# A change to a kernel

A Trainium2 kernel in raw Bass. Each change is traced through the code before it is run; then its result is given, and at the end why.

## The inputs

From the reference program:

~~~python
D_MODEL = 1024
BATCH = 1
SEQ = 256
DEPTH = 4
DEC_BATCH = 8
DEC_SEQ = 1
PAST_LEN = 256
PAGE_SIZE = 128
N_MIXERS = 3
N_RET_LAYERS = (DEPTH + 2) // 3
N_POOL_LAYERS = (DEPTH + 1) // 3
N_ATT_LAYERS = DEPTH // 3
RET_HEADS = 4
RET_DK = D_MODEL // RET_HEADS
RET_DV = 2 * D_MODEL // RET_HEADS
RET_CHUNK = 128
RET_IN = 2 * RET_HEADS * RET_DK + 2 * RET_HEADS * RET_DV
POOL_WINDOWS = (2, 4, 8, 16)
POOL_GROUPS = len(POOL_WINDOWS)
POOL_GW = D_MODEL // POOL_GROUPS
POOL_PREV = max(POOL_WINDOWS) - 1
ATT_GROUPS = ((128, 1), (512, 4), (2048, 16))
ATT_HEADS = 16
ATT_DH = D_MODEL // ATT_HEADS
ATT_IN = len(ATT_GROUPS) * 3 * ATT_HEADS * ATT_DH
FFN_HIDDEN = ((8 * D_MODEL + 3 * 256 - 1) // (3 * 256)) * 256
NORM_EPS = 1e-6
GN_EPS = 1e-5
NEG_INF = -1e30
kernel_name = 'hybrid_retention_pool_dilated_decoder_step'
_drawn_inputs = setup_inputs
def setup_inputs(seed: int = 0) -> dict:
    key = jax.random.key(seed)
    ks = jax.random.split(key, 16)
    d = D_MODEL
    def nrm(k, shape, scale=1.0):
        return jax.random.normal(k, shape, jnp.float32) * scale
    wb = [min(w, PAST_LEN) for (w, _) in ATT_GROUPS]
    return {
        'x_prompt': nrm(ks[0], (BATCH, SEQ, d)),
        'x_sample': nrm(ks[1], (DEC_BATCH, DEC_SEQ, d)),
        'state_ret': nrm(ks[2], (N_RET_LAYERS, DEC_BATCH, RET_HEADS, RET_DK, RET_DV)),
        'state_pool': nrm(ks[3], (N_POOL_LAYERS, DEC_BATCH, POOL_PREV, d)),
        'cache_kv_g0': nrm(ks[4], (N_ATT_LAYERS, DEC_BATCH, wb[0], 2, ATT_HEADS, ATT_DH)),
        'cache_kv_g1': nrm(ks[5], (N_ATT_LAYERS, DEC_BATCH, wb[1], 2, ATT_HEADS, ATT_DH)),
        'cache_kv_g2': nrm(ks[6], (N_ATT_LAYERS, DEC_BATCH, wb[2], 2, ATT_HEADS, ATT_DH)),
        'norm_gains': 1.0 + nrm(ks[7], (DEPTH, 4, d), 0.05),
        'w_in_ret': nrm(ks[8], (N_RET_LAYERS, d, RET_IN), d ** -0.5),
        'w_out_ret': nrm(ks[9], (N_RET_LAYERS, RET_HEADS * RET_DV, d), (RET_HEADS * RET_DV) ** -0.5),
        'w_grp_pool': nrm(ks[10], (N_POOL_LAYERS, POOL_GROUPS, POOL_GW, POOL_GW), POOL_GW ** -0.5),
        'scale_pool': 1.0 + nrm(ks[11], (N_POOL_LAYERS, d), 0.1),
        'w_in_attn': nrm(ks[12], (N_ATT_LAYERS, d, ATT_IN), d ** -0.5),
        'w_out_attn': nrm(ks[13], (N_ATT_LAYERS, d, d), d ** -0.5),
        'w_ffn_in': nrm(ks[14], (DEPTH, d, 2 * FFN_HIDDEN), d ** -0.5),
        'w_ffn_out': nrm(ks[15], (DEPTH, FFN_HIDDEN, d), FFN_HIDDEN ** -0.5),
    }
def setup_inputs(seed=0):
    import zlib
    import numpy as np
    out = dict(_drawn_inputs(seed))
    spreads = {}
    factors = {}
    for name, (base, spread) in spreads.items():
        noise = np.random.default_rng([zlib.crc32(name.encode()), seed]).standard_normal(out[name].shape)
        drawn = base * np.exp(spread * noise) if base else spread * noise
        out[name] = __import__('jax').numpy.asarray(drawn.astype(out[name].dtype))
    for name, factor in factors.items():
        out[name] = (out[name] * factor).astype(out[name].dtype)
    return out
~~~

## The kernel

This version passes the check below. Parts that the changes do not touch are left out, as marked.

~~~python
from contextlib import ExitStack
import numpy as np
import concourse.bass as bass
from concourse import mybir
F32 = mybir.dt.float32
F32R = mybir.dt.float32r
ALU = mybir.AluOpType
ACT = mybir.ActivationFunctionType
AX = mybir.AxisListType
P = 128
D = 1024
SEQ = 256
DECB = 8
T = SEQ + DECB
KD = D // P
# ... lines 16 to 18 left out
RH, RDK, RDV = 4, 256, 512
AH, ADH = 16, 64
# ... lines 21 to 25 left out
UC = 256
# ... lines 27 to 34 left out
def shape_tables():
# ... lines 36 to 56 left out
    att = np.zeros((P, ATT_TAB), np.float32)
    at = 0
    for c in range(2):
        for g, (w, dil) in enumerate(GROUPS):
# ... lines 61 to 65 left out
            at += (c + 1) * P
    for h in range(AH):
        att[:, at + h] = -s[0, h] * (P - n)
    b_new = np.full((P, AH), -1e30)
# ... lines 70 to 80 stand in the diff
     y_prompt, y_sample, ret_p, ret_s, pool_p, pool_s, kv0_p, kv0_s, kv1_p, kv1_s, kv2_p, kv2_s) = io
    caches, kv_p, kv_s = (cache0, cache1, cache2), (kv0_p, kv1_p, kv2_p), (kv0_s, kv1_s, kv2_s)
# ... lines 83 to 85 left out
    where = {}
    for sub in range(N_SUB):
# ... lines 88 to 124 left out
    for sub in range(N_SUB):
        end = where[sub + 1, "in"] if sub + 1 < N_SUB else NU
        whole = sub % 2 == 0 and sub // 2 % 3 == 0
        after = sub % 2 == 1 and sub // 2 % 3 == 0
# ... lines 129 to 131 left out
    pair_at = {}
    npair = 0
    for sub in range(N_SUB):
# ... lines 135 to 148 left out
    with ctx:
        def sb(name, shape, dt=F32, stack=ctx):
            return stack.enter_context(nc.sbuf_tensor(name, shape, dt))
        def sem(name):
            return ctx.enter_context(nc.semaphore(name))
        acc = ctx.enter_context(nc.psum_tensor("acc", [P, 4, 512], F32))
        mix = ctx.enter_context(nc.psum_tensor("mix", [P, 4, 512], F32))
# ... lines 156 to 160 left out
        sq = sb("sq", [P, KD, T])
        g_hi = sb("g_hi", [P, KD, T], F32R)
        g_lo = sb("g_lo", [P, KD, T], F32R)
# ... lines 164 to 166 left out
        rstd_post = sb("rstd_post", [P, T])
        rstd_pre = sb("rstd_pre", [P, T])
        ident, ones = tbase[:, 0:P], tbase[:, P:2 * P]
# ... lines 170 to 205 left out
        with ExitStack() as s:
            tatt = sb("tatt", [P, ATT_TAB], F32, s)
            aq = sb("aq", [P, 2, 3, 2, T], F32, s)
# ... lines 209 to 225 stand in the diff
        DT = tret[:, 0:RH * P].rearrange("p (h n) -> p h n", h=RH)
        XI = tret[:, RH * P:2 * RH * P].rearrange("p (h n) -> p h n", h=RH)
# ... lines 228 to 230 left out
        gT = sq[:, :, :].rearrange("p (r v) t -> p r v t", r=2)
        gstd, k_row = std, rstd_post[0:DECB, 0:RDK]
# ... lines 233 to 239 stand in the diff
        hi_split, lo_by_dve, lo_by_pool = sem("hi_split"), sem("lo_by_dve"), sem("lo_by_pool")
        unit_done, acc_read = sem("unit_done"), sem("acc_read")
# ... lines 242 to 244 left out
        ao_hi_ready, ao_lo_ready = sem("ao_hi_ready"), sem("ao_lo_ready")
# ... lines 246 to 269 left out
        prev_turned, prevT_ready, xn_ready, xn_turned, pout_ready, pool_stored = (
            sem("prev_turned"), sem("prevT_ready"), sem("xn_ready"), sem("xn_turned"), sem("pout_ready"),
# ... lines 272 to 278 stand in the diff
        srow_stored = [sem(f"srow_stored{i}") for i in range(2)]
# ... lines 280 to 285 stand in the diff
                        sem("dpv_read"))
# ... lines 287 to 298 left out
        def _(act):
            A = nc.scalar.activation
            def hi(u):
                if u >= NU:
                    return
                act.wait_ge(raw_landed[u % RAW], 16 * (u // RAW + 1))
                if u >= SPL:
                    act.wait_ge(unit_done, u - SPL + 1)
                A(w_hi[:, u % SPL, 0:size[u]], raw[:, u % RAW, 0:size[u]], ACT.Copy).then_inc(hi_split, 1)
            def pre_norm(sub):
                kind = 0 if sub % 2 == 0 else 2
# ... lines 310 to 463 left out
            def pool_mixer(sub):
                u0 = where[sub, "out"]
# ... lines 466 to 476 left out
                act.dma_start(pool_s[0, :, PREV - 1, :], pout[0:DECB, 1, :]).then_inc(pool_stored, 16)
                for g in range(4):
                    act.wait_ge(z_ready, g + 1)
                    A(g_hi[:, 2 * g:2 * g + 2, :], zf[:, g % 2], ACT.Copy).then_inc(z_hi_ready, 1)
                for p in range(4):
                    hi(u0 + p + 2)
                    post_square(sub, p)
# ... lines 484 to 503 stand in the diff
                    par = quad % 2
                    act.wait_ge(row_turned, n + 1)
                    dst = avrow[:, par, g] if kv else akrow
                    if kv == 0 and krows[0]:
                        act.wait_ge(kv_stored, 16 * krows[0])
                    if quad >= 2 and n % 6 == 0:
                        act.wait_ge(row_stored[par], 16 * 3 * (quad // 2))
                    if quad and n % 6 == 0:
                        act.wait_ge(srow_stored[1 - par], 16 * 6 * ((quad + 1) // 2))
                        act.wait_ge(new_in[1 - par], 16 * 6 * ((quad + 1) // 2))
                    A(dst, mix[:, 2, :].rearrange("p (c k) -> p c k", c=2), ACT.Copy)
                    A(srow[:, g, kv, :], mix[0:DECB, 3, 0:UC], ACT.Copy).then_inc(row_evac, 1)
                    act.wait_ge(row_evac, n + 1)
                    cols = slice(quad * UC, (quad + 1) * UC)
                    out = kv_p[g][0, 0].rearrange("w t h e -> w t (h e)")[:, kv, cols]
                    if g == 0:
                        src = dst[:, 1, :]
                    else:
                        out, src = out.rearrange("(c p) n -> p c n", p=P), dst
                    act.dma_start(out, src).then_inc(row_stored[par] if kv else kv_stored, 16)
                    if kv == 0:
                        krows[0] += 1
                    sout = kv_s[g][0, :, 0].rearrange("b t h e -> b t (h e)")[:, kv, cols]
                    act.dma_start(sout, srow[:, g, kv, :]).then_inc(srow_stored[par], 16)
                def exps(i):
# ... lines 529 to 583 stand in the diff
                for par in range(2):
                    act.wait_ge(row_stored[par], 16 * 6)
                    act.wait_ge(srow_stored[par], 16 * 12)
# ... lines 587 to 597 left out
            for j in range(6):
                act.wait_ge(fin_turned, j + 1)
                half = slice((j % 2) * 512, (j % 2) * 512 + 512)
                if j < 4:
                    A(rows_out[:, j // 2, half], mix[:, j, :], ACT.Copy).then_inc(fin_ready, 1)
# ... lines 603 to 609 left out
        def _(dve):
            TT, TS, STT = nc.vector.tensor_tensor, nc.vector.tensor_scalar, nc.vector.scalar_tensor_tensor
# ... lines 612 to 616 left out
            def link(ins):
                dve.wait_ge(dve_step, mark(ins))
            def wide(ap, n):
                return ap.unsqueeze(1).broadcast_to([ap.shape[0], n, ap.shape[-1]])
            def lo(u):
                if u >= NU or on_pool[u]:
                    return
                dve.wait_ge(hi_split, u + 1)
                TT(w_lo[:, u % SPL, 0:size[u]], raw[:, u % RAW, 0:size[u]],
                   w_hi[:, u % SPL, 0:size[u]].bitcast(F32), ALU.subtract).then_inc(lo_by_dve, 1)
            def pair_bank(pair):
                return acc[:, 2 * (pair % 2):2 * (pair % 2) + 2, 0:T]
# ... lines 629 to 792 left out
            def pool_mixer(sub):
# ... lines 794 to 805 left out
                for g, w in enumerate(WINDOWS):
                    pair = xn[:, 2 * g:2 * g + 2, :]
                    link(nc.vector.tensor_copy(pad[:, 0, :, 16:], pair[:, :, 0:SEQ]))
                    for lev in range(g + 1):
                        sh, src, dst = 2 ** lev, pad[:, lev % 2], pad[:, 1 - lev % 2, :, 16:]
                        if lev == g:
                            dst = wsum[:, :, 0:SEQ]
# ... lines 813 to 819 left out
                    TT(zf[:, g % 2], wsum[:], pair, ALU.subtract).then_inc(z_ready, 1)
                for p in range(4):
# ... lines 822 to 828 stand in the diff
                    a = 64 * (hh % 2)
# ... lines 830 to 911 stand in the diff
            for sub in range(N_SUB):
# ... lines 913 to 923 left out
        def _(pool):
            TT = nc.gpsimd.tensor_tensor
            def lo(u):
                if u >= NU or not on_pool[u]:
                    return
                pool.wait_ge(hi_split, u + 1)
                TT(w_lo[:, u % SPL, 0:size[u]], raw[:, u % RAW, 0:size[u]],
                   w_hi[:, u % SPL, 0:size[u]].bitcast(F32), ALU.subtract).then_inc(lo_by_pool, 1)
            def ret_mixer(sub):
                r = ret_subs.index(sub)
                u0 = where[sub, "in"]
# ... lines 935 to 952 left out
            def ffn(sub):
                lay = sub // 2
                u0 = where[sub, "in"]
                for j in range(KF // 2):
                    lo(u0 + 2 * j + 2)
                    pool.wait_ge(h_hi_ready, (KF // 2) * lay + j + 1)
                    TT(h_lo[:, 2 * j:2 * j + 2, :], hid[:, j % 2], h_hi[:, 2 * j:2 * j + 2, :].bitcast(F32),
                       ALU.subtract).then_inc(h_lo_ready, 1)
# ... lines 961 to 964 left out
            for sub in range(N_SUB):
                if sub % 2:
                    ffn(sub)
                elif sub == POOL_SUB:
                    pool.wait_ge(unit_done, where[sub, "in"])
                    nc.gpsimd.memset(pad[:], 0.0).then_inc(pad_zeroed, 1)
                    for g in range(4):
                        pool.wait_ge(z_hi_ready, g + 1)
                        TT(g_lo[:, 2 * g:2 * g + 2, :], zf[:, g % 2], g_hi[:, 2 * g:2 * g + 2, :].bitcast(F32),
                           ALU.subtract).then_inc(z_lo_ready, 1)
                    for p in range(4):
                        lo(where[sub, "out"] + p + 2)
# ... lines 977 to 984 stand in the diff
                    for p in range(4):
                        lo(where[sub, "out"] + p + 2)
# ... lines 987 to 989 left out
        def _(pe):
            MM, TR = nc.tensor.matmul, nc.tensor.transpose
            def proj(u, pair, x_hi, x_lo, ks, first=True, last=True, ready=None, at=0,
                     done=True, between=()):
                between = dict(enumerate(between))
# ... lines 995 to 998 left out
                if first and pair >= 2:
                    pe.wait_ge(acc_read, pair - 1)
# ... lines 1001 to 1020 left out
            def g_ready(sub):
                def wait(k):
                    pe.wait_ge(g_lo_ready, gbase(sub) + k + 1)
                return wait
# ... lines 1025 to 1030 left out
            def pre_stat(sub):
                column_sums([(sq[:, 0, :], (pre_summed, sub + 1)), (sq[:, 1, :], None)], stat)
# ... lines 1033 to 1064 left out
                def query(n):
                    g, b = 32 * r + n, n % 8
                    pe.wait_ge(st_updated, g + 1)
                    for vt in range(4):
                        for kt in range(2):
                            ins = MM(mix[:, 0, vt * 8 + b:vt * 8 + b + 1],
                                     st_out[:, g % 2, kt, vt * P:(vt + 1) * P],
                                     rq[:, (n // 8) % 2, kt, SEQ + b:SEQ + b + 1], start=(kt == 0), stop=(kt == 1))
                    ins.then_inc(qs_done, 1)
# ... lines 1074 to 1177 left out
            def ffn(sub):
                lay = sub // 2
                u0, uo = where[sub, "in"], where[sub, "out"]
                p0, po = pair_at[sub, "in"], pair_at[sub, "out"]
# ... lines 1182 to 1190 left out
            def pool_mixer(sub):
# ... lines 1192 to 1200 left out
                for bank in range(4):
                    for k in range(4):
                        a, b = (SEQ - PREV, SEQ) if bank < 2 else (SEQ, T)
                        ins = TR(mix[0:b - a, bank, k * P:(k + 1) * P], xn[:, 4 * (bank % 2) + k, a:b], ident)
                    ins.then_inc(xn_turned, 1)
                for g in range(4):
                    pe.wait_ge(z_lo_ready, g + 1)
# ... lines 1208 to 1222 stand in the diff
                        ins = TR(mix[0:DECB, 3, t * P:(t + 1) * P], src[:, t, SEQ:T], ident)
                    ins.then_inc(row_turned, 1)
                    turned[0] += 1
                def values(i):
                    quad, hh, c = i // 8, i % 8 // 2, i % 2
                    pe.wait_ge(pt_ready, i + 1)
                    if i:
                        pe.wait_ge(pv_read, i)
                    pe.wait_ge(row_evac, 6 * (quad + 1))
                    t = hh // 2
                    blocks = [(g, kb) for g in range(3) for kb in range(c + 1)]
                    for n, (g, kb) in enumerate(blocks):
                        ins = MM(mix[:, 1, 2 * P:3 * P], avrow[:, quad % 2, g, kb, t * P:(t + 1) * P],
                                 pT[:, n * P:(n + 1) * P], start=(n == 0), stop=(n == len(blocks) - 1))
                    ins.then_inc(pv_done, 1)
                def turn_probs(i):
                    n = 3 * (i % 2 + 1)
                    pe.wait_ge(p_ready, i + 1)
                    if i:
                        pe.wait_ge(pt_ready, i)
# ... lines 1243 to 1327 stand in the diff
                elif sub == POOL_SUB:
                    pool_mixer(sub)
                elif sub == ATT_SUB:
# ... lines 1331 to 1364 left out
~~~

## The check

Each version is built for the chip and then run in the instruction-level simulator with its race detector on. The run must end, and the outputs must be finite and agree with the reference within bounds. A version can fail by a data race, a semaphore race, a deadlock, NaN or inf, wrong values, a read of memory that it has not written, or a refusal by the build. The simulator fills memory that was never written with NaN and refuses most reads of bytes that still belong to an earlier tile.

## Change 1, to the kernel above

~~~diff
--- before.py
+++ after.py
@@ -70,11 +70,16 @@
     for h in range(AH):
         b_new[0:64, h] = -s[1, h] * 4.0 * (64 - n[0:64])
         b_new[64:80, h] = -s[2, h] * 16.0 * (16 - n[0:16])
-        b_new[96:99, h] = 0.0
+        b_new[list(NEW_ROW), h] = 0.0
     att[:, at + AH:at + 2 * AH] = b_new
+    at += 2 * AH
+    for b in range(DECB):
+        for j, g in enumerate((1, 1, 1, 1, 2, 2, 0, 1)):
+            att[[DECB * g + b, 32 + DECB * g + b], at + 8 * b + j] = 1.0
     return base, ret, pool, att
 RET_TAB = 2 * RH * P + RH + DECB
-ATT_TAB = 3 * P + 6 * P + 2 * AH
+NEW_ROW = (96, 112, 80)
+ATT_TAB = 3 * P + 6 * P + 2 * AH + 8 * DECB
 def trunk(nc, io):
     (x_prompt, x_sample, state_ret, state_pool, cache0, cache1, cache2, gains_d, w_in_ret, w_out_ret,
      w_grp, scale_pool, w_in_attn, w_out_attn, w_ffn_in, w_ffn_out, t_base, t_ret, t_pool, t_att,
@@ -209,17 +214,13 @@
             ak = sb("ak", [P, 2, 3, 2, T], F32, s)
             avrow = sb("avrow", [P, 2, 3, 2, UC], F32, s)
             srow = sb("srow", [DECB, 3, 2, UC], F32, s)
-            sc = sb("sc", [P, 2, 6 * P], F32, s)
+            sc0 = sb("sc0", [P, 3 * P], F32, s)
+            sc1 = sb("sc1", [P, 6 * P], F32, s)
             pT = sb("pT", [P, 6 * P], F32, s)
-            nmax = sb("nmax", [P, 2], F32, s)
-            lsum = sb("lsum", [P, 2], F32, s)
-            rl = sb("rl", [P, 2], F32, s)
             kc = sb("kc", [P, DECB, 2, UC], F32, s)
             vc = sb("vc", [P, DECB, 2, UC], F32, s)
-            dS = sb("dS", [P, 2, DECB, 4], F32, s)
-            dP = sb("dP", [32, 227], F32, s)
-            dPT = sb("dPT", [P, 2, 32], F32, s)
-            dst = sb("dst", [32, 4], F32, s)
+            qs = sb("qs", [P, UC], F32R, s)
+            qsel = sb("qsel", [P, 2, P], F32R, s)
         with ExitStack() as s:
             rows_out = sb("rows_out", [P, 2, D], F32, s)
             srows_out = sb("srows_out", [DECB, D], F32, s)
@@ -233,7 +234,19 @@
         av = sq[:, 0:2, :]
         akrow = sq[:, 4:6, 0:UC]
         dprod = sq[:, 2:4, 0:UC]
+        dP, dst = sq[0:32, 6, 0:UC], sq[0:32, 7, 2 * P:2 * P + 4]
+        dS = sq[:, 7, 0:64].rearrange("p (x b h) -> p x b h", x=2, b=DECB)
+        dPT = sq[:, 7, 64:128].rearrange("p (x n) -> p x n", x=2)
+        nmax, lsum, rl = rstd_post[:, 0:2], rstd_post[:, 2:4], rstd_post[:, 4:6]
+        qstage = sq[:, 7, 132:180].rearrange("p (t r) -> p t r", t=2)
+        sc = (sc0, sc1)
         TB = (tatt[:, 0:3 * P], tatt[:, 3 * P:9 * P])
+        def round_at(n):
+            m = n - 8
+            return 8 * (m // 9) + m % 9 if m >= 0 and m % 9 < 8 else None
+        def scores_in(i):
+            wide_bank = mix[:, 2:4, :] if i <= 24 else acc[:, 2 * (i % 2):2 * (i % 2) + 2, :]
+            return wide_bank.rearrange("p b n -> p (b n)")
         dbias = tatt[:, 9 * P:9 * P + 2 * AH].rearrange("p (x h) -> p x h", x=2)
         in_x, in_tab = sem("in_x"), sem("in_tab")
         raw_landed = [sem(f"raw_landed{i}") for i in range(RAW)]
@@ -272,7 +285,7 @@
             sem("pool_stored"))
         z_ready, z_hi_ready, z_lo_ready, pad_zeroed = (
             sem("z_ready"), sem("z_hi_ready"), sem("z_lo_ready"), sem("pad_zeroed"))
-        tab_att, cache_zeroed, cache_in = sem("tab_att"), sem("cache_zeroed"), sem("cache_in")
+        tab_att, cache_zeroed, kc_in, vc_in = sem("tab_att"), sem("cache_zeroed"), sem("kc_in"), sem("vc_in")
         row_turned, row_evac, kv_stored = sem("row_turned"), sem("row_evac"), sem("kv_stored")
         new_in = [sem(f"new_in{i}") for i in range(2)]
         row_stored = [sem(f"row_stored{i}") for i in range(2)]
@@ -280,6 +293,8 @@
         sc_done, sc_biased, max_ready, p_exp, rl_ready, p_ready = (
             sem("sc_done"), sem("sc_biased"), sem("max_ready"), sem("p_exp"), sem("rl_ready"), sem("p_ready"))
         pt_done, pt_ready, pv_done, pv_read = sem("pt_done"), sem("pt_ready"), sem("pv_done"), sem("pv_read")
+        qr_turned, qs_hi, qs_ready, qsel_ready = sem("qr_turned"), sem("qs_hi"), sem("qs_ready"), sem("qsel_ready")
+        q_staged = sem("q_staged")
         qb_done, qb_read, ds_ready, ds_turned, dmax_ready, dp_exp, dp_ready, dpt_done, dpt_ready, dpv_done, \
             dpv_read = (sem("qb_done"), sem("qb_read"), sem("ds_ready"), sem("ds_turned"), sem("dmax_ready"),
                         sem("dp_exp"), sem("dp_ready"), sem("dpt_done"), sem("dpt_ready"), sem("dpv_done"),
@@ -484,20 +499,20 @@
                 act.wait_ge(pool_stored, 48)
                 post_std(sub)
             def att_mixer(sub):
-                u0, p0 = where[sub, "in"], pair_at[sub, "in"]
-                act.wait_ge(cache_zeroed, 1)
+                u0, p0, uo = where[sub, "in"], pair_at[sub, "in"], where[sub, "out"]
+                act.wait_ge(cache_zeroed, 2)
                 act.dma_start(tatt[:], t_att).then_inc(tab_att, 16)
-                def caches_in(quad):
-                    for kv, buf in ((0, kc), (1, vc)):
-                        cols = slice(quad * UC, (quad + 1) * UC)
-                        def view(c):
-                            return c[0].rearrange("b w t h e -> w b t (h e)")[:, :, kv, cols]
-                        act.dma_start(buf[:, :, 0, :], view(cache0)).then_inc(cache_in, 16)
-                        v1 = cache1[0].rearrange("b (w s) t h e -> w b s t (h e)", s=4)[:, :, 0, kv, cols]
-                        act.dma_start(buf[0:64, :, 1, :], v1).then_inc(cache_in, 16)
-                        v2 = cache2[0].rearrange("b (w s) t h e -> w b s t (h e)", s=16)[:, :, 0, kv, cols]
-                        act.dma_start(buf[64:80, :, 1, :], v2).then_inc(cache_in, 16)
-                caches_in(0)
+                def cache_part(quad, kv):
+                    buf, landed = ((kc, kc_in), (vc, vc_in))[kv]
+                    cols = slice(quad * UC, (quad + 1) * UC)
+                    v0 = cache0[0].rearrange("b w t h e -> w b t (h e)")[:, :, kv, cols]
+                    act.dma_start(buf[:, :, 0, :], v0).then_inc(landed, 16)
+                    v1 = cache1[0].rearrange("b (w s) t h e -> w b s t (h e)", s=4)[:, :, 0, kv, cols]
+                    act.dma_start(buf[0:64, :, 1, :], v1).then_inc(landed, 16)
+                    v2 = cache2[0].rearrange("b (w s) t h e -> w b s t (h e)", s=16)[:, :, 0, kv, cols]
+                    act.dma_start(buf[64:80, :, 1, :], v2).then_inc(landed, 16)
+                cache_part(0, 0)
+                cache_part(0, 1)
                 krows = [0]
                 def row_out(n):
                     quad, g, kv = n // 6, n // 2 % 3, n % 2
@@ -529,55 +544,77 @@
                     c = i % 2
                     n = 3 * P * (c + 1)
                     act.wait_ge(max_ready, i + 1)
-                    A(sc[:, i % 2, 0:n], sc[:, i % 2, 0:n], ACT.Exp, bias=nmax[:, i % 2:i % 2 + 1],
+                    A(sc[i % 2][:, 0:n], sc[i % 2][:, 0:n], ACT.Exp, bias=nmax[:, i % 2:i % 2 + 1],
                       accum_out=lsum[:, i % 2:i % 2 + 1]).then_inc(p_exp, 1)
                     act.wait_ge(rl_ready, i + 1)
-                    A(sc[:, i % 2, 0:n], sc[:, i % 2, 0:n], ACT.Copy, scale=rl[:, i % 2:i % 2 + 1])\
+                    A(sc[i % 2][:, 0:n], sc[i % 2][:, 0:n], ACT.Copy, scale=rl[:, i % 2:i % 2 + 1])\
                         .then_inc(p_ready, 1)
                 def turned_out(i):
                     n = 3 * P * (i % 2 + 1)
                     act.wait_ge(pt_done, i + 1)
                     A(pT[:, 0:n], mix[:, 0:2, :].rearrange("p b n -> p (b n)")[:, 0:n], ACT.Copy)\
                         .then_inc(pt_ready, 1)
-                def decode(quad):
-                    act.wait_ge(dmax_ready, quad + 1)
-                    A(dP[:], mix[0:32, 2, 0:227], ACT.Exp, bias=dst[:, 0:1], accum_out=dst[:, 1:2])\
-                        .then_inc(dp_exp, 1)
+                def decode(quad, s):
+                    if s == 0:
+                        act.wait_ge(qr_turned, quad + 1)
+                        A(qs[0:3 * DECB, :], mix[0:3 * DECB, 2, 0:UC], ACT.Copy).then_inc(qs_hi, 1)
+                    if s <= 3:
+                        act.wait_ge(tab_att, 16)
+                        if quad or s:
+                            act.wait_ge(qb_done, 8 * quad + 2 * s)
+                        at = 9 * P + 2 * AH + 16 * s
+                        A(qsel[:].rearrange("p b (j r) -> p (b j) r", j=8),
+                          tatt[:, at:at + 16].unsqueeze(2).broadcast_to([P, 16, 16]), ACT.Copy).then_inc(qsel_ready, 1)
+                    if s == 5:
+                        act.wait_ge(dmax_ready, quad + 1)
+                        A(dP, mix[0:32, 2, 0:2 * P], ACT.Exp, bias=dst[:, 0:1], accum_out=dst[:, 1:2])\
+                            .then_inc(dp_exp, 1)
+                        if quad < 3:
+                            act.wait_ge(qb_read, 8 * quad + 8)
+                            cache_part(quad + 1, 0)
                 def new_rows(quad):
                     act.wait_ge(row_evac, 6 * (quad + 1))
+                    if quad:
+                        act.wait_ge(dpv_read, 2 * quad)
+                        cache_part(quad, 1)
                     for g in range(3):
                         for kv, buf in ((0, kc), (1, vc)):
-                            act.dma_start(buf[96 + g:97 + g, :, 1, :], srow[:, g, kv, :])\
+                            act.dma_start(buf[NEW_ROW[g]:NEW_ROW[g] + 1, :, 1, :], srow[:, g, kv, :])\
                                 .then_inc(new_in[quad % 2], 16)
-                for quad in range(5):
-                    for s in range(9):
-                        if quad == 4 and s > 8:
-                            break
-                        n = 9 * quad + s
-                        if quad < 4:
-                            hi(u0 + n + 2)
-                        prev_slot = n - 1
-                        if 0 <= prev_slot < 36 and prev_slot % 3:
-                            row_out(2 * (prev_slot // 3) + prev_slot % 3 - 1)
-                        if quad and s == 0:
-                            new_rows(quad - 1)
-                        if quad:
-                            if 1 <= s:
-                                turned_out(8 * (quad - 1) + s - 1)
-                            if s < 8:
-                                exps(8 * (quad - 1) + s)
-                            else:
-                                decode(quad - 1)
-                                if quad < 4:
-                                    act.wait_ge(dpv_read, quad)
-                                    caches_in(quad)
+                def ao_hi(k):
+                    A(g_hi[:, k, :], y[:, k, :], ACT.Copy).then_inc(ao_hi_ready, 1)
+                for n in range(36):
+                    quad, s = n // 9, n % 9
+                    hi(u0 + n + 2)
+                    if quad:
+                        decode(quad - 1, s)
+                    if n and (n - 1) % 3:
+                        row_out(2 * ((n - 1) // 3) + (n - 1) % 3 - 1)
+                    if quad and s == 0:
+                        new_rows(quad - 1)
+                    if round_at(n - 1) is not None:
+                        turned_out(round_at(n - 1))
+                    if round_at(n) is not None:
+                        exps(round_at(n))
+                row_out(23)
+                new_rows(3)
+                decode(3, 0)
+                for i in range(24, 32):
+                    if i < 31:
+                        exps(i + 1)
+                    turned_out(i)
+                    if i == 24:
+                        act.wait_ge(unit_done, u0 + 36)
+                        act.wait_ge(pv_read, 24)
+                        act.wait_ge(dpv_read, 6)
+                    if i < 30:
+                        ao_hi(i - 24)
+                    decode(3, i - 23)
                 act.wait_ge(kv_stored, 16 * 12)
-                for k in range(KD):
-                    if k == 0:
-                        act.wait_ge(pv_read, 32)
-                        act.wait_ge(dpv_read, 4)
-                    A(g_hi[:, k, :], y[:, k, :], ACT.Copy).then_inc(ao_hi_ready, 1)
-                uo = where[sub, "out"]
+                act.wait_ge(pv_read, 32)
+                act.wait_ge(dpv_read, 8)
+                for k in (6, 7):
+                    ao_hi(k)
                 for p in range(4):
                     hi(uo + p + 2)
                     post_square(sub, p)
@@ -822,7 +859,7 @@
                     lo(u0 + p + 2)
                     post_evac(sub, p, u0 + p)
             def att_mixer(sub):
-                u0, p0 = where[sub, "in"], pair_at[sub, "in"]
+                u0, p0, uo = where[sub, "in"], pair_at[sub, "in"], where[sub, "out"]
                 s_first = slopes()[0]
                 def pv_evac(i):
                     quad, hh, c = i // 8, i % 8 // 2, i % 2
@@ -830,82 +867,101 @@
                     dve.wait_ge(pv_done, i + 1)
                     nc.vector.tensor_copy(y[a:a + 64, 2 * quad + hh // 2, c * P:(c + 1) * P],
                                           mix[a:a + 64, 1, 2 * P:3 * P]).then_inc(pv_read, 1)
-                def scores(i):
+                def biased(i):
                     quad, hh, c = i // 8, i % 8 // 2, i % 2
                     n = 3 * P * (c + 1)
                     if i == 0:
                         dve.wait_ge(tab_att, 16)
                     dve.wait_ge(sc_done, i + 1)
-                    STT(sc[:, i % 2, 0:n], TB[c], -float(s_first[4 * quad + hh]),
-                        mix[:, 2:4, :].rearrange("p b n -> p (b n)")[:, 0:n], ALU.mult, ALU.add)\
-                        .then_inc(sc_biased, 1)
+                    STT(sc[i % 2][:, 0:n], TB[c], -float(s_first[4 * quad + hh]), scores_in(i)[:, 0:n],
+                        ALU.mult, ALU.add).then_inc(sc_biased, 1)
                     dve.wait_ge(sc_biased, i + 1)
-                    nc.vector.tensor_reduce(nmax[:, i % 2:i % 2 + 1], sc[:, i % 2, 0:n], AX.X, ALU.max,
+                    nc.vector.tensor_reduce(nmax[:, i % 2:i % 2 + 1], sc[i % 2][:, 0:n], AX.X, ALU.max,
                                             negate=True).then_inc(max_ready, 1)
+                def inverse(i):
                     dve.wait_ge(p_exp, i + 1)
                     nc.vector.reciprocal(rl[:, i % 2:i % 2 + 1], lsum[:, i % 2:i % 2 + 1]).then_inc(rl_ready, 1)
-                def decode(q):
-                    dve.wait_ge(cache_in, 16 * 6 * (q + 1))
-                    dve.wait_ge(new_in[q % 2], 16 * 6 * (q // 2 + 1))
-                    for b in range(DECB):
-                        dve.wait_ge(qb_done, 8 * q + b + 1)
-                        TT(dprod[:, 0, :], kc[:, b, 0, :], mix[:, 2 + b % 2, 0:UC], ALU.mult)
-                        TT(dprod[0:99, 1, :], kc[0:99, b, 1, :], mix[0:99, 2 + b % 2, UC:2 * UC], ALU.mult)\
-                            .then_inc(qb_read, 1)
-                        dve.wait_ge(qb_read, 8 * q + b + 1)
-                        nc.vector.tensor_reduce(dS[:, 0, b, :], dprod[:, 0, :].rearrange("p (h e) -> p h e", h=4),
-                                                AX.X, ALU.add)
-                        ins = nc.vector.tensor_reduce(dS[0:99, 1, b, :],
-                                                      dprod[0:99, 1, :].rearrange("p (h e) -> p h e", h=4),
-                                                      AX.X, ALU.add)
-                        link(ins)
-                    TT(dS[:, 0], dS[:, 0], wide(dbias[:, 0, 4 * q:4 * q + 4], DECB), ALU.add)
-                    TT(dS[0:99, 1], dS[0:99, 1], wide(dbias[0:99, 1, 4 * q:4 * q + 4], DECB), ALU.add)\
-                        .then_inc(ds_ready, 1)
-                    dve.wait_ge(ds_turned, q + 1)
-                    nc.vector.tensor_reduce(dst[:, 0:1], mix[0:32, 2, 0:227], AX.X, ALU.max, negate=True)\
-                        .then_inc(dmax_ready, 1)
-                    dve.wait_ge(dp_exp, q + 1)
-                    link(nc.vector.reciprocal(dst[:, 2:3], dst[:, 1:2]))
-                    TS(dP[:], dP[:], dst[:, 2:3], None, ALU.mult).then_inc(dp_ready, 1)
-                    dve.wait_ge(dpt_done, q + 1)
-                    nc.vector.tensor_copy(dPT[:, 0, :], mix[:, 3, 0:32])
-                    nc.vector.tensor_copy(dPT[0:99, 1, :], mix[0:99, 3, 32:64]).then_inc(dpt_ready, 1)
-                    dve.wait_ge(dpv_done, q + 1)
-                    for t in range(2):
+                def decode(q, s):
+                    if s == 0:
+                        dve.wait_ge(qs_hi, q + 1)
+                        TT(qs[32:32 + 3 * DECB, :], mix[0:3 * DECB, 2, 0:UC], qs[0:3 * DECB, :].bitcast(F32),
+                           ALU.subtract).then_inc(qs_ready, 1)
+                    if s == 1:
+                        dve.wait_ge(kc_in, 16 * 3 * (q + 1))
+                        dve.wait_ge(new_in[q % 2], 16 * 6 * (q // 2 + 1))
+                    if 1 <= s <= 4:
+                        for b in (2 * s - 2, 2 * s - 1):
+                            dve.wait_ge(qb_done, 8 * q + b + 1)
+                            TT(dprod, kc[:, b], mix[:, 2 + b % 2, :].rearrange("p (x n) -> p x n", x=2), ALU.mult)\
+                                .then_inc(qb_read, 1)
+                            dve.wait_ge(qb_read, 8 * q + b + 1)
+                            link(nc.vector.tensor_reduce(dS[:, :, b, :],
+                                                         dprod.rearrange("p x (h e) -> p x h e", h=4),
+                                                         AX.X, ALU.add))
+                    if s == 4:
+                        TT(dS, dS, dbias[:, :, 4 * q:4 * q + 4].unsqueeze(2).broadcast_to([P, 2, DECB, 4]),
+                           ALU.add).then_inc(ds_ready, 1)
+                    if s == 5:
+                        dve.wait_ge(ds_turned, q + 1)
+                        nc.vector.tensor_reduce(dst[:, 0:1], mix[0:32, 2, 0:2 * P], AX.X, ALU.max, negate=True)\
+                            .then_inc(dmax_ready, 1)
+                        dve.wait_ge(dp_exp, q + 1)
+                        link(nc.vector.reciprocal(dst[:, 2:3], dst[:, 1:2]))
+                        TS(dP, dP, dst[:, 2:3], None, ALU.mult).then_inc(dp_ready, 1)
+                    if s == 6:
+                        dve.wait_ge(vc_in, 16 * 3 * (q + 1))
+                        dve.wait_ge(dpt_done, q + 1)
+                        nc.vector.tensor_copy(sq[:, 7, 64:128], mix[:, 3, 2 * P:2 * P + 64])\
+                            .then_inc(dpt_ready, 1)
+                    if s >= 7:
+                        t = s - 7
+                        dve.wait_ge(dpv_done, 2 * q + t + 1)
                         for half in range(2):
                             a = 64 * half
-                            src = mix[a:a + 64, 2, 32 * t:32 * t + 32].rearrange("p (b h) -> p b h", h=4)
+                            src = mix[a:a + 64, 3, 320 + 32 * t:352 + 32 * t].rearrange("p (b h) -> p b h", h=4)
                             ins = nc.vector.tensor_copy(y[a:a + 64, 2 * q + t, SEQ:T], src[:, :, 2 * t + half])
-                    ins.then_inc(dpv_read, 1)
-                for quad in range(5):
-                    for s in range(9):
-                        n = 9 * quad + s
-                        if quad < 4:
-                            lo(u0 + n + 2)
-                            par, g, kind = quad % 2, s // 3, s % 3
-                            dve.wait_ge(unit_done, u0 + n + 1)
-                            if kind == 0:
-                                STT(aq[:, par, g], pair_bank(p0 + n), ADH ** -0.5, wide(rstd_pre[:], 2),
-                                    ALU.mult, ALU.mult).then_inc(acc_read, 1)
-                            else:
-                                TT(ak[:, par, g] if kind == 1 else av, pair_bank(p0 + n),
-                                   wide(rstd_pre[:], 2), ALU.mult).then_inc(acc_read, 1)
-                        if quad:
-                            a = 8 * (quad - 1) + s
-                            if s >= 2:
-                                pv_evac(a - 2)
-                            if s == 0 and quad >= 2:
-                                pv_evac(a - 1)
-                            if s < 8:
-                                scores(a)
-                        if quad and s == 8:
-                            decode(quad - 1)
-                pv_evac(31)
-                for k in range(KD):
+                        ins.then_inc(dpv_read, 1)
+                def ao_lo(k):
                     dve.wait_ge(ao_hi_ready, k + 1)
                     TT(g_lo[:, k, :], y[:, k, :], g_hi[:, k, :].bitcast(F32), ALU.subtract).then_inc(ao_lo_ready, 1)
-                uo = where[sub, "out"]
+                for n in range(36):
+                    quad, s = n // 9, n % 9
+                    lo(u0 + n + 2)
+                    if quad:
+                        decode(quad - 1, s)
+                    par, g, kind = quad % 2, s // 3, s % 3
+                    dve.wait_ge(unit_done, u0 + n + 1)
+                    if kind == 0:
+                        STT(aq[:, par, g], pair_bank(p0 + n), ADH ** -0.5, wide(rstd_pre[:], 2),
+                            ALU.mult, ALU.mult).then_inc(acc_read, 1)
+                    else:
+                        TT(ak[:, par, g] if kind == 1 else av, pair_bank(p0 + n),
+                           wide(rstd_pre[:], 2), ALU.mult).then_inc(acc_read, 1)
+                    if s == 7:
+                        dve.wait_ge(acc_read, p0 + n)
+                        if quad:
+                            dve.wait_ge(qr_turned, quad)
+                        nc.vector.tensor_copy(qstage.rearrange("p t (g b) -> p g t b", g=3),
+                                              aq[:, par, :, :, SEQ:T]).then_inc(q_staged, 1)
+                    if round_at(n - 2) is not None:
+                        pv_evac(round_at(n - 2))
+                    if round_at(n) is not None:
+                        biased(round_at(n))
+                        inverse(round_at(n))
+                decode(3, 0)
+                for i in range(24, 32):
+                    if i < 31:
+                        biased(i + 1)
+                    if i > 24:
+                        pv_evac(i - 1)
+                    if i < 31:
+                        inverse(i + 1)
+                    decode(3, i - 23)
+                    if 25 <= i <= 30:
+                        ao_lo(i - 25)
+                pv_evac(31)
+                for k in (6, 7):
+                    ao_lo(k)
                 for p in range(4):
                     lo(uo + p + 2)
                     post_evac(sub, p, uo + p)
@@ -977,8 +1033,10 @@
                 elif sub == ATT_SUB:
                     pool.wait_ge(lo_by_pool, lo_count[where[sub, "in"] + 1])
                     pool.wait_ge(unit_done, where[sub, "in"])
-                    nc.gpsimd.memset(kc[64:96, :, 1, :], 0.0)
-                    nc.gpsimd.memset(vc[64:96, :, 1, :], 0.0).then_inc(cache_zeroed, 1)
+                    nc.gpsimd.memset(qs[:].bitcast(F32), 0.0).then_inc(cache_zeroed, 1)
+                    pool.wait_ge(cache_zeroed, 1)
+                    nc.gpsimd.memset(kc[64:P, :, 1, :], 0.0)
+                    nc.gpsimd.memset(vc[64:P, :, 1, :], 0.0).then_inc(cache_zeroed, 1)
                     pool.wait_ge(cache_zeroed, 1)
                     for n in range(36):
                         lo(where[sub, "in"] + n + 2)
@@ -1208,15 +1266,29 @@
                     proj(where[sub, "out"] + g, pair_at[sub, "out"] + g, g_hi, g_lo, [2 * g, 2 * g + 1])
             def att_mixer(sub):
                 u0, p0 = where[sub, "in"], pair_at[sub, "in"]
-                turned = [0]
+                uo, po = where[sub, "out"], pair_at[sub, "out"]
+                turned, scored = [0], [0]
+                def banks_free():
+                    if turned[0]:
+                        pe.wait_ge(row_evac, turned[0])
+                    if scored[0]:
+                        pe.wait_ge(sc_biased, min(scored[0], 25))
+                def decode_read(q, s):
+                    if s == 0:
+                        pe.wait_ge(qs_ready, q + 1)
+                    elif s <= 4:
+                        pe.wait_ge(qb_read, 8 * q + 2 * s)
+                    elif s == 5:
+                        pe.wait_ge(dp_exp, q + 1)
+                    elif s == 6:
+                        pe.wait_ge(dpt_ready, q + 1)
+                    else:
+                        pe.wait_ge(dpv_read, 2 * q + s - 6)
                 def turn_rows(m):
                     quad, g, kind = m // 9, m % 9 // 3, m % 3
                     src = ak[:, quad % 2, g] if kind == 1 else av
                     pe.wait_ge(acc_read, p0 + m + 1)
-                    if turned[0]:
-                        pe.wait_ge(row_evac, turned[0])
-                    if quad >= 1 and m % 9 == 1:
-                        pass
+                    banks_free()
                     for t in range(2):
                         for c in range(2):
                             TR(mix[:, 2, c * UC + t * P:c * UC + (t + 1) * P], src[:, t, c * P:(c + 1) * P], ident)
@@ -1243,85 +1315,99 @@
                     for j in range(n):
                         if j == 4:
                             pe.wait_ge(pv_read, i)
-                        ins = TR(mix[:, j // 4, (j % 4) * P:(j % 4 + 1) * P], sc[:, i % 2, j * P:(j + 1) * P], ident)
+                        ins = TR(mix[:, j // 4, (j % 4) * P:(j % 4 + 1) * P], sc[i % 2][:, j * P:(j + 1) * P], ident)
                     ins.then_inc(pt_done, 1)
                 def scores(i):
                     quad, hh, c = i // 8, i % 8 // 2, i % 2
                     a, t = 64 * (hh % 2), hh // 2
                     n = (c + 1) * P
-                    if i:
-                        pe.wait_ge(sc_biased, i)
-                    pe.wait_ge(row_evac, turned[0])
+                    if i <= 24:
+                        banks_free()
+                        pe.wait_ge(acc_read, p0 + 9 * quad + 8)
+                    else:
+                        pe.wait_ge(acc_read, p0 + 36)
+                        if i >= 27:
+                            pe.wait_ge(sc_biased, i - 1)
                     for g in range(3):
                         at = g * n
-                        ins = MM(mix[:, 2 + at // 512, at % 512:at % 512 + n],
-                                 aq[a:a + 64, quad % 2, g, t, c * P:(c + 1) * P],
+                        ins = MM(scores_in(i)[:, at:at + n], aq[a:a + 64, quad % 2, g, t, c * P:(c + 1) * P],
                                  ak[a:a + 64, quad % 2, g, t, 0:n], start=True, stop=True)
                     ins.then_inc(sc_done, 1)
-                def decode(q):
+                    scored[0] += 1
+                def decode(q, s):
                     par = q % 2
-                    pe.wait_ge(sc_biased, 8 * (q + 1))
-                    pe.wait_ge(row_evac, turned[0])
-                    for b in range(DECB):
-                        bank = 2 + b % 2
-                        if 8 * q + b - 1 > 0 and b >= 2:
-                            pe.wait_ge(qb_read, 8 * q + b - 1)
+                    banks_free()
+                    if s == 0:
+                        pe.wait_ge(q_staged, q + 1)
                         for t in range(2):
-                            def query(g):
-                                return aq[:, par, g, t, SEQ + b:SEQ + b + 1]
-                            MM(mix[:, bank, t * P:(t + 1) * P], query(0).broadcast_to([P, P]), ident,
+                            ins = TR(mix[0:3 * DECB, 2, t * P:(t + 1) * P], qstage[:, t], ident)
+                        ins.then_inc(qr_turned, 1)
+                    if s == 1:
+                        pe.wait_ge(qs_ready, q + 1)
+                    if 1 <= s <= 4:
+                        pe.wait_ge(qsel_ready, 4 * q + s)
+                        for b in (2 * s - 2, 2 * s - 1):
+                            MM(mix[:, 2 + b % 2, 0:UC], qsel[:, b % 2, 6 * 16:6 * 16 + 1].broadcast_to([P, P]), qs[:],
                                start=True, stop=True)
-                            cols = slice(UC + t * P, UC + (t + 1) * P)
-                            MM(mix[0:64, bank, cols], query(1).broadcast_to([P, 64]), ident, start=True, stop=True)
-                            MM(mix[64:96, bank, cols], query(2).broadcast_to([P, 32]), ident, start=True, stop=True)
-                            ins = MM(mix[96:99, bank, cols], aq[:, par, 0:3, t, SEQ + b], ident,
-                                     start=True, stop=True)
-                        ins.then_inc(qb_done, 1)
-                    pe.wait_ge(ds_ready, q + 1)
-                    TR(mix[0:32, 2, 0:P], dS[:, 0].rearrange("p b h -> p (b h)"), ident)
-                    TR(mix[0:32, 2, P:P + 99], dS[0:99, 1].rearrange("p b h -> p (b h)"), ident[0:99, 0:99])\
-                        .then_inc(ds_turned, 1)
-                    pe.wait_ge(dp_ready, q + 1)
-                    TR(mix[:, 3, 0:32], dP[:, 0:P], ident[0:32, 0:32])
-                    TR(mix[0:99, 3, 32:64], dP[:, P:P + 99], ident[0:32, 0:32]).then_inc(dpt_done, 1)
-                    pe.wait_ge(dpt_ready, q + 1)
-                    for b in range(DECB):
-                        for t in range(2):
-                            out = mix[:, 2, 32 * t + 4 * b:32 * t + 4 * b + 4]
-                            MM(out, vc[:, b, 0, t * P:(t + 1) * P], dPT[:, 0, 4 * b:4 * b + 4],
-                               start=True, stop=False)
-                            ins = MM(out, vc[0:99, b, 1, t * P:(t + 1) * P], dPT[0:99, 1, 4 * b:4 * b + 4],
-                                     start=False, stop=True)
-                    ins.then_inc(dpv_done, 1)
-                for quad in range(5):
-                    for s in range(9):
-                        n = 9 * quad + s
-                        if quad < 4:
-                            proj(u0 + n, p0 + n, g_hi, g_lo, KK, ready=g_ready(sub) if n == 0 else None)
-                            if n == 0:
-                                pre_stat(sub)
-                        if quad >= 2 and s == 0:
-                            pe.wait_ge(dpv_read, quad - 1)
-                        if 0 <= n - 1 < 36 and (n - 1) % 3:
-                            if quad and s > 0:
-                                pe.wait_ge(sc_biased, 8 * (quad - 1) + min(s, 8))
-                            turn_rows(n - 1)
-                        if quad:
-                            a = 8 * (quad - 1) + s
-                            if s >= 2:
-                                values(a - 2)
-                            if s == 0 and quad >= 2:
-                                values(a - 1)
-                            if s >= 1:
-                                turn_probs(a - 1)
-                            if s < 8:
-                                scores(a)
-                            else:
-                                decode(quad - 1)
+                            MM(mix[:, 2 + b % 2, UC:2 * UC], qsel[:, b % 2, :], qs[:], start=True, stop=True)\
+                                .then_inc(qb_done, 1)
+                    if s == 5:
+                        pe.wait_ge(ds_ready, q + 1)
+                        for x in range(2):
+                            ins = TR(mix[0:32, 2, x * P:(x + 1) * P], dS[:, x].rearrange("p b h -> p (b h)"), ident)
+                        ins.then_inc(ds_turned, 1)
+                    if s == 6:
+                        pe.wait_ge(dp_ready, q + 1)
+                        for x in range(2):
+                            ins = TR(mix[:, 3, 2 * P + 32 * x:2 * P + 32 * x + 32], dP[:, x * P:(x + 1) * P],
+                                     ident[0:32, 0:32])
+                        ins.then_inc(dpt_done, 1)
+                    if s >= 7:
+                        t = s - 7
+                        pe.wait_ge(dpt_ready, q + 1)
+                        for b in range(DECB):
+                            out = mix[:, 3, 320 + 32 * t + 4 * b:324 + 32 * t + 4 * b]
+                            for x in range(2):
+                                ins = MM(out, vc[:, b, x, t * P:(t + 1) * P], dPT[:, x, 4 * b:4 * b + 4],
+                                         start=(x == 0), stop=(x == 1))
+                        ins.then_inc(dpv_done, 1)
+                def ao_wait(k):
+                    pe.wait_ge(ao_lo_ready, k + 1)
+                for n in range(36):
+                    quad, s = n // 9, n % 9
+                    if n == 0:
+                        proj(u0, p0, g_hi, g_lo, KK, ready=g_ready(sub))
+                        pre_stat(sub)
+                    else:
+                        proj(u0 + n, p0 + n, g_hi, g_lo, KK,
+                             between=(lambda: decode(quad - 1, s),) if quad else ())
+                    if quad:
+                        decode_read(quad - 1, s)
+                    if n and (n - 1) % 3:
+                        turn_rows(n - 1)
+                    if round_at(n - 2) is not None:
+                        values(round_at(n - 2))
+                    if round_at(n - 1) is not None:
+                        turn_probs(round_at(n - 1))
+                    if round_at(n) is not None:
+                        scores(round_at(n))
+                turn_rows(35)
+                decode(3, 0)
+                for i in range(24, 32):
+                    if i < 31:
+                        scores(i + 1)
+                    if i > 24:
+                        values(i - 1)
+                    turn_probs(i)
+                    decode_read(3, i - 24)
+                    decode(3, i - 23)
+                pe.wait_ge(sc_biased, 32)
+                proj(uo, po, g_hi, g_lo, [0, 1, 2, 3], last=False, ready=ao_wait, done=False)
                 values(31)
-                for p in range(4):
-                    proj(where[sub, "out"] + p, pair_at[sub, "out"] + p, g_hi, g_lo, KK,
-                         ready=(lambda k: pe.wait_ge(ao_lo_ready, k + 1)) if p == 0 else None)
+                proj(uo, po, g_hi, g_lo, [4, 5], first=False, last=False, ready=ao_wait, at=4, done=False)
+                proj(uo, po, g_hi, g_lo, [6, 7], first=False, ready=ao_wait, at=6)
+                for p in range(1, 4):
+                    proj(uo + p, po + p, g_hi, g_lo, KK)
             for sub in range(N_SUB):
                 if sub % 2:
                     ffn(sub)
~~~

### Trace

1. Inventory, in diff order.
 - Tables: new rows move to `NEW_ROW` 96, 112, 80; 64 selector columns are added.
 - Buffers: `sc` becomes `sc0`, `sc1`; `qs` and `qsel` (F32R) are new; `dP`, `dst`, `dS`, `dPT`, `qstage` alias `sq`; `nmax`, `lsum`, `rl` alias `rstd_post`. `round_at` and `scores_in` are added.
 - Semaphores: `kc_in`, `vc_in`, `qr_turned`, `qs_hi`, `qs_ready`, `qsel_ready`, `q_staged`.
 - ACT and DVE: decode split into stages s=0..8; 36 slots plus a tail for rounds 25 to 31.
 - Pool: zeroes `qs`, then `kc`, `vc` from partition 64 up.
 - PE: `banks_free`, decode inside `proj`, late scores in `acc`, first output projection cut in three.

2. Does the selector match the rows? Group list (1,1,1,1,2,2,0,1), 16 rows each: rows 0..63 g1, 64..95 g2, 96..111 g0, 112..127 g1. New rows: g0 at 96, g1 at 112, g2 at 80; all agree, and so do cache rows 0..63 and 64..79. Column 96 broadcast gives g0 for the `cache0` half. Rows `8g+b` and `32+8g+b` pick hi and lo. The table start is 9P+2·AH and ACT reads 16 columns at 16s, so b=2s and 2s+1.

3. Space. Removed: sc 6144, dP 908, dS 256, dPT 256, small ones 40, total 7604 bytes per partition. Added: 1536+3072+1024+1024+256 = 6912. It shrinks.

4. Aliases in `sq[:, 7]`, 264 wide: dS 0:64, dPT 64:128, qstage 132:180, dst 256:260; disjoint. dP is plane 6, dprod 2:4, akrow 4:6, av 0:2; disjoint. The later `post_square` follows `act.wait_ge(dpv_read, 8)` and `kv_stored` 192. In `rstd_post` the columns 0:2, 2:4, 4:6 are apart; its owners outside attention are in lines partly left out.

5. Unwritten bytes? The K=128 matmul reads all of `qs`. Pool zeroes all 128 partitions, ACT waits `cache_zeroed` 2, then writes 0:24; DVE writes 32:56; the rest stays zero. `qsel` is written whole. `kc`/`vc` half 1: 0:64 and 64:80 by DMA, 80:128 zeroed, three rows overwritten. The kc memset carries no increment, but every Q7 core takes its share of kc before vc, and vc's increment needs all cores. `cache_in` is replaced on both halves: `kc_in` 48(q+1) at s=1, `vc_in` 48(q+1) at s=6.

6. Operand rules. `TT(qs[32:56], mix[0:24,...], qs[0:24])`: one PSUM input, output quadrant 1. The dS add has three free dims with a stride-0 middle, within the 3-D patterns. `qstage` copy has [3,2,8]. Both operands of the selector matmul are F32R. The memset writes `qs[:].bitcast(F32)`: could a builder check on rounded F32R producers object? The Trainium skill does not say; the value is zero and every nonzero write goes out as F32R.

7. `round_at`: n=8→0, 15→7, 16→none, 17→8, 33→23, 34→none, 35→24. Scores(0) at n=8 needs `acc_read` p0+8, which covers slots 0..7, including aq and ak of g2. Values(7) falls at n=17 and turn_probs(7) at n=16. Values(0) at n=10 needs `row_evac` 6, given by ACT at n=9. Nothing is skipped.

8. n=9. PE `decode(0,0)`: row_evac≥5 (ACT n=8), sc_biased≥1 (DVE n=8), q_staged 1 (DVE n=7, after acc_read p0+7 covers slot 6). It transposes into bank 2. ACT copies to qs and increments qs_hi; DVE subtracts; `decode_read` waits qs_ready before turn_rows(8). n=10: qsel_ready 1 came from ACT at s=0; b=0 goes to bank 2, b=1 to bank 3; ACT overwrites qsel only after qb_done 2. Quad 3, s=0: qb_done 24 closes the previous quad.

9. Can mid-`proj` decode deadlock? Every decode stage on PE waits on something made in an earlier slot: ds_ready at s=4, dp_ready at s=5, dpt_ready at s=6. In the same slot ACT and DVE wait for PE's completed stage and for each other. At s=5 DVE waits ds_turned, posts dmax_ready, ACT posts dp_exp, DVE continues; ACT's `cache_part` follows qb_read 8q+8. No cycle appears.

10. Banks. Scores, rows and decode share banks 2 and 3; each writer passes `banks_free`, and each decode read is closed by `decode_read` (the last, stage 8 of quad 3, has none, but attention writes neither bank after it). dPT's 256:320 and values' 320:384 in bank 3 are apart, and s=6 to s=7 is ordered by dpt_ready. Decode values groups open one after another, so a start flag clears no unfinished sum. Bank 1: turn_probs at j=4 waits pv_read, values waits pt_ready.

11. Caches. `cache_part(q,1)` waits dpv_read 2q, which PE and DVE reach at s=8 of the previous quad, so vc is free. `new_rows` writes kc rows after the same wait. With new_in parity, q=2 needs 192 on index 0; that parity's next issue is two quads away. srow reuse waits `new_in[1-par]`, 96 at quad 1 and 2, 192 at quad 3.

12. Score buffers: even i has c=0, 384 columns in sc0; odd has 768 in sc1. biased(i) rewrites after sc_done(i), issued behind turn_probs(i-2), and the Trainium skill on TensorE says matmuls complete in program order. In the tail scores(i+1) precede turn_probs(i), but turn_probs(i-1), reader of the same buffer, is an iteration earlier.

13. Tail. Scores(25) uses acc banks 2:4, 26 uses 0:2, after acc_read p0+36; 27 waits sc_biased 26, which frees 25's. i=25: values(24) needs pt_ready 25, from ACT at i=24 after exps(25), fed by biased(25) and inverse(25). turn_probs(25) needs pv_read 25; DVE gets there after decode(3,1), whose matmuls PE issued at i=24. i=28: ds_turned 4, dmax_ready 4 and dp_exp 4 resolve as in step 9. i=31 runs decode(3,8).

14. Output. `ao_hi` 0..5 start after unit_done u0+36, pv_read 24, dpv_read 6, so no projection still reads g_hi and y planes 0..5 are complete. Planes 6, 7 wait for 32 and 8. ao_lo(k) lags one iteration. PE waits sc_biased 32 before `proj(uo, po)` touches acc; values(31) between the parts writes mix only. How `proj` applies `at`, `first` and `between` is left out.

15. Weighing: no printed line gives a fault. The riskiest new accesses are `qs` read over 128 partitions, closed by the Pool memset plus `act.wait_ge(cache_zeroed, 2)`, and late scores in `acc`, closed by acc_read p0+36 and `sc_biased, i - 1`. Residual risk lies in the F32R memset and the unseen body of `proj`. A pass is expected.

Verdict before the run: it passes the check (chance of passing: 80 in 100).

### Result

The version passed the check. It also gave the right result on a Trainium2 chip.

## Why change 1 passed

A near version failed with a data race:

~~~text
PsumBankConflict: PSUM bank conflict (core 0): PE WRITE(mix) and the earlier DVE READ(mix) both use PSUM bank 7, partitions 0-31, and nothing orders them: the earlier instruction is DVE instruction #485 and engine PE is only synchronized with DVE instructions through #482.
Prior Instruction I-3952 : DVE TensorCopy wait:S[dpt_done]>=1 out=[dt.float32@sq_set+1912:[[2112, 128], [1, 64]]] in=[dt.float32@mix_set+1792:[[2048, 128], [1, 64]]]  update:S[dpt_ready]++1
[cut]
~~~

From that version to this one:

~~~diff
--- before.py
+++ after.py
@@ -610,6 +610,5 @@
                     if i < 30:
                         ao_hi(i - 24)
-                    if i == 28:
-                        decode(3, 5)
+                    decode(3, i - 23)
                 act.wait_ge(kv_stored, 16 * 12)
                 act.wait_ge(pv_read, 32)
@@ -959,6 +958,6 @@
                         inverse(i + 1)
                     decode(3, i - 23)
-                    if i >= 26:
-                        ao_lo(i - 26)
+                    if 25 <= i <= 30:
+                        ao_lo(i - 25)
                 pv_evac(31)
                 for k in (6, 7):
@@ -1282,4 +1281,8 @@
                     elif s == 5:
                         pe.wait_ge(dp_exp, q + 1)
+                    elif s == 6:
+                        pe.wait_ge(dpt_ready, q + 1)
+                    else:
+                        pe.wait_ge(dpv_read, 2 * q + s - 6)
                 def turn_rows(m):
                     quad, g, kind = m // 9, m % 9 // 3, m % 3
@@ -1399,9 +1402,8 @@
                     decode_read(3, i - 24)
                     decode(3, i - 23)
-                    if i == 30:
-                        pe.wait_ge(sc_biased, 31)
-                        proj(uo, po, g_hi, g_lo, list(range(6)), last=False, ready=ao_wait, done=False)
+                pe.wait_ge(sc_biased, 32)
+                proj(uo, po, g_hi, g_lo, [0, 1, 2, 3], last=False, ready=ao_wait, done=False)
                 values(31)
-                pe.wait_ge(sc_biased, 32)
+                proj(uo, po, g_hi, g_lo, [4, 5], first=False, last=False, ready=ao_wait, at=4, done=False)
                 proj(uo, po, g_hi, g_lo, [6, 7], first=False, ready=ao_wait, at=6)
                 for p in range(1, 4):
~~~

Bank 3 of `mix` is the fragile place. Decode stage 6 transposes the probabilities into columns 256:320, and the DVE `tensor_copy` of those 64 columns raises `dpt_ready`. In quad 0 this is slot n=15. There PE goes on to `turn_rows(14)`, whose `TR(mix[0:DECB, 3, ...` writes other columns of the same bank. `banks_free()` waits only for `row_evac` and for earlier `sc_biased`, and neither follows that copy.

This version orders the two with `elif s == 6: pe.wait_ge(dpt_ready, q + 1)` in `decode_read`. The `else` branch, `dpv_read` at `2 * q + s - 6`, does the same for stages 7 and 8.

The near version lacked both branches. Its message fits: DVE #485 waits `dpt_done>=1`, reads `mix_set+1792` (3·512+256) over 64 columns and updates `dpt_ready`, while PE is synchronized only through #482. The PE instruction is not named. It is likely the eight-row transpose of `turn_rows(14)`, the first later PE write to that bank, which lies within partitions 0-31.

The deciding rule is in the message and in the Trainium skill's PSUM page: engines must be ordered per bank and 32-partition quadrant, whichever columns they touch. On a chip such an overlap raises `PSUM_COLLISION` and can corrupt reads. The near version on a chip is not run.

The trace in hindsight. The forecast was right. Step 10 decided it: "each decode read is closed by `decode_read`" is exactly what the near version lacked at stages 6 to 8, though the step did not walk slot n=15 or set `turn_rows` against the copy. Its ranking in step 15 put `qs` and the late scores in `acc` first, not this bank. Step 6 left open whether the builder takes the zero memset through `bitcast(F32)`; the build accepted it. Steps 14 and 15 rested on the left-out body of `proj`, and step 4 partly on unseen owners of `rstd_post`; the right results in the simulator and on the chip settle these for this program.

To carry over. When small decode stages are interleaved with other PE work in shared PSUM banks, check for every PSUM read by another engine that a wait of PE covers that read before PE's next write to the same bank and quadrant, even at disjoint columns.
